# Two-layer decoder: windowed attention, gated linear attention, feed-forward blocks, RMS norms

A Trainium2 kernel in raw Bass, and a series of changes to it. Each change is traced through the code, then its result is given.

The sync queue streams 189 weight blocks through the four slots of `wst`, and each block is split into a high part in `whi` and a low part in `wlo`, two ring slots each, counted by `w_split`. The tensor engine forms every product with a weight block as three float32r matmuls over these parts and the split activations (`xhi`, `xlo`, `hhi`, `hlo`), and counts finished blocks in `w_used`. The scalar and vector engines build the splits (with gpsimd for the weight blocks), the RMS sums, softmax, SiLU and gate terms, and read results out of the eight banks of `ps`. No scheduler is involved: every order between engines and loads comes from explicit semaphores, such as `lo_done`, `acc_done`, `norm_mm`, `std_done` and `tile_read`.

## The inputs

The reference program's inputs, by name, type and shape:

~~~text
x_prompt: float32 [1, 512, 1024]
x_sample: float32 [8, 8, 1024]
cache_k: float32 [1, 8, 128, 4, 64]
cache_v: float32 [1, 8, 128, 4, 64]
state_gla: float32 [1, 8, 4, 128, 256]
norm_mix: float32 [2, 1024]
norm_ffn: float32 [2, 1024]
norm_final: float32 [1024]
w_attn_in: float32 [1, 1024, 1536]
w_attn_out: float32 [1, 1024, 1024]
attn_sinks: float32 [1, 16]
w_gla_in: float32 [1, 1024, 3088]
w_gla_gate_up: float32 [1, 16, 512]
b_gla_gate: float32 [1, 512]
gla_out_norm: float32 [1, 256]
w_gla_out: float32 [1, 1024, 1024]
w_ffn_in: float32 [2, 1024, 5632]
w_ffn_out: float32 [2, 2816, 1024]
~~~

## The kernel

This version passes the check below. Parts that the changes do not touch are left out, as marked.

~~~python
from contextlib import ExitStack
import numpy as np
import concourse.bass as bass
from concourse import mybir
F32 = mybir.dt.float32
FR = mybir.dt.float32r
BF16 = mybir.dt.bfloat16
U8 = mybir.dt.uint8
WIDTH = {F32: 4, FR: 4, BF16: 2, U8: 1}
ALU = mybir.AluOpType
ACT = mybir.ActivationFunctionType
P = 128
D = 1024
KC = D // P
NP_TOK = 512
NB, NT = 8, 8
NS_TOK = NB * NT
N = NP_TOK + NS_TOK
H = N // 2
NQB = NP_TOK // P
TT = NQB + 1
WIN = 128
HD = 64
NKV, GRP = 4, 4
CTX = WIN + NT
GH, DK, DV = 4, 128, 256
CH = 64
NCH = NP_TOK // CH
FF = 2816
FC = FF // P
RANK = 16
EPS = 1e-6
NEG = -1.0e30
SLOPES = np.exp2(-8.0 * np.arange(1, NKV * GRP + 1, dtype=np.float32) / np.float32(NKV * GRP)).astype(np.float32)
B_V0, B_K, B_Q, B_O0 = 0, 2, 4, 12
B_F1 = [20, 121]
B_F2 = [64, 165]
B_VG, B_GATE, B_VG2, B_HEAD, B_O1 = 88, 92, 93, 97, 113
NBLK = 189
YS = 320
HI_PARTS = [(1, B_F1[0] + 2, True), (B_F1[0] + 2, B_F2[0] + 24, False),
            (B_F2[0] + 24, B_F1[1] + 2, True), (B_F1[1] + 2, NBLK, False)]
STAGE = 4
RING = 2
N_CONST, N_ATTC, N_GLAC = 10, 4, 4
class Tally:
    def __init__(self, sem, keys):
        self.sem = sem
        self.value = {k: i + 1 for i, k in enumerate(keys)}
        self.seen = 0
    def __getitem__(self, key):
        return self.value[key]
    def one(self, *key):
        self.seen += 1
        key = key[0] if len(key) == 1 else key
        assert self.value[key] == self.seen, (key, self.value[key], self.seen)
        return 1
class Chain:
    def __init__(self, eng, sem):
        self.eng, self.sem, self.n = eng, sem, 0
    def link(self, ins):
        self.n += 1
        ins.then_inc(self.sem, 1)
        self.eng.wait_ge(self.sem, self.n)
def tiles_in_order():
    out = [("K", 0), ("K", 1)] + [("Q", n) for n in range(8)] + [("gate", 0), ("q", 0), ("k", 0)]
    for h in range(GH):
        out += head_blocks(h)
    return out
def head_blocks(h):
    return [[("q", 1), ("k", 1), ("r", 0), ("r", 1)], [("q", 2), ("k", 2), ("r", 2), ("r", 3)],
            [("q", 3), ("k", 3), ("r", 4), ("r", 5)], [("r", 6), ("r", 7)]][h]
def gla_tensor_events():
    out = [("z", 0)]
    for h in range(GH):
        out += [("z", h + 1)] if h + 1 < GH else []
        out += [(w, h - 1) for w in ("y0", "y1", "ys")] if h else []
        out += [(w, h) for w in ("at", "ats", "ke", "kes", "u0", "u1", "u2", "u3", "o0", "o1", "os",
                                 "v0", "v1", "v2", "v3")]
    return out + [(w, GH - 1) for w in ("y0", "y1", "ys")]
def gla_vector_events():
    out = [(w, 0) for w in ("z", "la", "scan", "d1", "d2", "q1", "k1", "k2", "q2")]
    for h in range(GH):
        n = h + 1 < GH
        out += ([("yt", h - 1), ("lo", h - 1)] if h else []) + ([("z", h + 1)] if n else [])
        out += [(w, h) for w in ("at", "ats", "qm", "km")] + ([("la", h + 1), ("scan", h + 1)] if n else [])
        out += [("sa", h), ("sb", h)] + ([(w, h + 1) for w in ("d1", "d2", "q1", "k1", "k2")] if n else [])
        out += [(w, h) for w in ("v", "rs", "on")] + ([("q2", h + 1)] if n else [])
    return out + [("yt", GH - 1), ("lo", GH - 1)]
def gla_scalar_events():
    out = [(w, 0) for w in ("abs", "exp", "ln", "e1", "e2", "ek", "dec", "e3")]
    for h in range(GH):
        n = h + 1 < GH
        out += ([("hi", h - 1)] if h else []) + ([(w, h + 1) for w in ("abs", "exp", "ln")] if n else [])
        out += [("ke", h)] + ([(w, h + 1) for w in ("e1", "e2", "ek", "dec")] if n else [])
        out += [(w, h) for w in ("og", "sq", "rt")] + ([("e3", h + 1)] if n else [])
    return out + [("hi", GH - 1)]
def raw(ap):
    return ap.bitcast(F32)
def build(nc, io):
    with ExitStack() as es:
        def sem(name):
            return es.enter_context(nc.semaphore(name))
        arena = es.enter_context(nc.sbuf_tensor("arena", [P, 212800], U8))
        here = [16512]
        def at(name, off, shape, dt=F32):
            return nc.alloc_sbuf_tensor_at(name, shape, dt, offset=off)
        def take(nbytes):
            off = here[0]
            here[0] += (nbytes + 31) // 32 * 32
            return off
        def sb(name, shape, dt=F32):
            return at(name, take(int(np.prod(shape[1:])) * WIDTH[dt]), shape, dt)
        x = sb("x", [P, KC, N])
# ... lines 115 to 153 left out
        QT = at("QT", r1, [P, 8, N])
        KT = at("KT", r1 + 18432, [P, 2, N])
        V = at("V", r1 + 23040, [P, TT, 256])
        OS = at("OS", r1 + 28160, [P, 2, 256])
# ... lines 158 to 163 left out
        SC = at("SC", tail + 8192, [P, 2, 2, 260])
        silr = at("silr", hhi_at, [P, KC, N])
        QK = at("QK", hlo_at, [P, KC, N])
        VG = at("VG", r1, [P, TT, D])
# ... lines 168 to 175 left out
        AT = at("AT", r2 + 9216, [P, TT, P])
        S = at("S", r2 + 11776, [P, NCH, DV])
# ... lines 178 to 181 left out
        S0 = at("S0", tail + 2304, [P, NB, DV])
        cm = at("cm", tail + 10496, [P, 4 * P], U8)
        cms = at("cms", tail + 11008, [NS_TOK, NS_TOK], U8)
        eye8 = at("eye8", tail + 11072, [P, NB, NB])
        scanm = at("scanm", tail + 11328, [P, N], BF16)
        QS = sq
        gd = sq
        junk = acc
        ps = es.enter_context(nc.psum_tensor("ps", [P, 8, 512], F32))
        s_x = [sem(f"x_loaded{c}") for c in range(KC)]
        s_gain = sem("gains_loaded")
        s_const = sem("constants_loaded")
        s_attc = sem("attention_tables_loaded")
        s_glac = sem("gla_tables_loaded")
        s_out = sem("outputs_stored")
        arrived = [sem(f"weights_arrived{i}") for i in range(STAGE)]
        zeroed = sem("zero_written")
        hi_split = sem("weights_hi_split")
        act_split = sem("weights_hi_split_by_scalar")
        w_split = sem("weights_split")
# ... lines 202 to 224 left out
        def pair(b):
            return ps[:, b:b + 2, 0:H]
        def cols(t, c):
            return t[:, c, :].rearrange("p (a n) -> p a n", a=2)
        def halves(t):
            return t[:, :].rearrange("p (a n) -> p a n", a=2)
        @block.sync
        def _(sp):
            w = io["w_blocks"]
            sp.dma_start(wst[:, 0, :], w[0]).then_inc(arrived[0], 16)
            for n in range(1, STAGE):
                if n == 2:
                    for c in range(2, KC):
                        sp.dma_start(x[:, c, :], io["x"][:, c, :]).then_inc(s_x[c], 16)
                sp.dma_start(wst[:, n, :], w[n]).then_inc(arrived[n], 16)
                if n == 2:
                    consts = (("epsc", epsc), ("mean1", mean1), ("ident", ident), ("sinkp", sinkp), ("sinks", sinks),
                              ("bm", bm), ("bgate", bgate), ("gnorm", gnorm), ("wup", wup), ("km1", km1))
                    assert len(consts) == N_CONST
                    for name, t in consts:
                        sp.dma_start(t[tuple(slice(None) for _ in t.shape)], io[name]).then_inc(s_const, 16)
            def load(n, slot):
                sp.wait_ge(w_split, n - (STAGE - 1))
                sp.dma_start(wst[:, slot, :], w[n]).then_inc(arrived[slot], 16)
            with sp.Fori(1, NBLK // STAGE) as r:
                for slot in range(STAGE):
                    load(r * STAGE + slot, slot)
            for n in range(NBLK // STAGE * STAGE, NBLK):
                load(n, n % STAGE)
            for c in range(KC):
                sp.wait_ge(y_done, c + 1)
                sp.dma_start(io["y"][:, c, :], x[:, c, :]).then_inc(s_y, 16)
            sp.wait_ge(s_y, 16 * KC)
        @block.gpsimd
        def _(pool):
            def split(n, slot, laps, first, own, k):
                if own:
                    pool.wait_ge(arrived[slot], 16 * laps)
                    if not first:
                        pool.wait_ge(w_used, n - (RING - 1))
                    nc.gpsimd.tensor_tensor(whi[:, slot % RING, :], wst[:, slot, :], zero[:, :].broadcast_to([P, 1024]),
                                            ALU.add).then_inc(hi_split, 1)
                pool.wait_ge(hi_split if own else act_split, k)
                nc.gpsimd.tensor_tensor(wlo[:, slot % RING, :], wst[:, slot, :], raw(whi[:, slot % RING, :]),
                                        ALU.subtract).then_inc(w_split, 1)
            nc.gpsimd.memset(zero[:, :], 0.0).then_inc(zeroed, 1)
            pool.wait_ge(zeroed, 1)
            done = {True: 0, False: 0}
            for n0, n1, own in HI_PARTS:
                k0 = done[own] + 1
                laps = (n1 - n0) // STAGE
                head = range(n0, n0 + STAGE) if n0 < STAGE else ()
                if n0 < STAGE:
                    pool.wait_ge(w_split, n0)
                for n in head:
                    split(n, n % STAGE, n // STAGE + 1, n < RING, own, k0 + n - n0)
                m0 = n0 + len(head)
                laps = (n1 - m0) // STAGE
                with pool.Fori(0, laps) as r:
                    for j in range(STAGE):
                        n = m0 + j
                        split(r * STAGE + n, n % STAGE, r + (n // STAGE + 1), False, own, r * STAGE + (k0 + n - n0))
                for n in range(m0 + laps * STAGE, n1):
                    split(n, n % STAGE, n // STAGE + 1, False, own, k0 + n - n0)
                done[own] += n1 - n0
        @block.tensor
        def _(pe):
            mm = nc.tensor.matmul
            def three(out, stat, mov, start, stop):
                mm(out, stat[0], mov[0], start=start, stop=False)
                mm(out, stat[0], mov[1], start=False, stop=False)
                return mm(out, stat[1], mov[0], start=False, stop=stop)
            def feature_block(b, slot, src, c0, nch, first, last, fresh=None, part=None):
                lo, hi = part or (0, nch)
                for c in range(lo, hi):
                    if fresh is not None:
                        pe.wait_ge(lo_done, KC * fresh + c + 1)
                    w = slice(c * P, (c + 1) * P)
                    for a in range(2):
                        s = slice(a * H, (a + 1) * H)
                        ins = three(ps[:, b + a, 0:H], (whi[:, slot, w], wlo[:, slot, w]),
                                    (src[0][:, c0 + c, s], src[1][:, c0 + c, s]),
                                    first and c == 0, last and c == nch - 1)
                return ins
            xs, hs = (xhi, xlo), (hhi, hlo)
            def tile(n, b, src, before=None):
                pe.wait_ge(w_split, n + 1)
                if before is not None:
                    pe.wait_ge(tile_read.sem, tile_read[before])
                feature_block(b, n % RING, src, 0, KC, True, True).then_inc(w_used, 1)
            def norm_sums(k, b, columns):
                if k == 0:
                    pe.wait_ge(s_const, 16 * N_CONST)
                pe.wait_ge(acc_done, KC * (k + 1))
                for a in range(2):
                    ins = mm(ps[:, b + a, 0:H], mean1[:, :], acc[:, a * H:(a + 1) * H], start=True, stop=True)
                if columns:
                    for t in range(TT):
                        m = min(P, N - t * P)
                        ins = mm(ps[0:m, 2, 2 * t:2 * t + 2], acc[:, t * P:t * P + m], mean1[:, 0:2],
                                 start=True, stop=True)
                ins.then_inc(norm_mm, 1)
            def v_blocks(n0, nblk, width, fresh=None, norm_before=None):
                per = KC // nblk
                for i in range(nblk):
                    n = n0 + i
                    pe.wait_ge(w_split, n + 1)
                    for c in range(per):
                        k = i * per + c
                        if fresh is not None:
                            pe.wait_ge(lo_done, KC * fresh + k + 1)
                        if k == norm_before:
                            norm_sums(fresh, 0, True)
                        w = slice(c * width, (c + 1) * width)
                        for t in range(TT):
                            m = min(P, N - t * P)
                            tok = slice(t * P, t * P + m)
                            ins = three(ps[0:m, 3 + t, 0:width], (xhi[:, k, tok], xlo[:, k, tok]),
                                        (whi[:, n % RING, w], wlo[:, n % RING, w]), k == 0, k == KC - 1)
                    ins.then_inc(w_used, 1)
            v_blocks(B_V0, 2, 256, fresh=0, norm_before=KC - 1)
            pe.wait_ge(std_done, 1)
            tile(B_K, 0, xs)
            pe.wait_ge(v_read.sem, v_read[0, 0])
            tile(B_K + 1, 2, xs)
            tile(B_Q, 0, xs, before=("K", 0))
            pe.wait_ge(v_read.sem, v_read[0, TT - 1])
            pe.wait_ge(tile_read.sem, tile_read["K", 1])
            def scores(s):
                par = s % 2
# ... lines 355 to 416 left out
            def turn_out(s):
                par = s % 2
                pe.wait_ge(os_done, s - 31)
                if s >= 34:
                    pe.wait_ge(o_lo, 8 + s - 33)
                for t in range(2):
                    ins = mm(ps[:, par, t * P:(t + 1) * P], OS[:, par, t * P:(t + 1) * P], ident[:, :],
                             start=True, stop=True, is_transpose=True)
                ins.then_inc(ot_done, 1)
            for s in range(43):
                n, i = divmod(s, NQB)
                if n + 1 < 8:
                    blk = B_Q + n + 1
                    if i == 0:
                        pe.wait_ge(w_split, blk + 1)
                        pe.wait_ge(tile_read.sem, tile_read["Q", n])
                    ins = feature_block(0, blk % RING, xs, 0, KC, True, True, part=(2 * i, 2 * i + 2))
# ... lines 434 to 448 left out
            def ffn(l):
                k = 2 * l + 1
                pe.wait_ge(w_split, B_F1[l] + 1)
                pe.wait_ge(x_new, KC * k - 1)
                feature_block(0, B_F1[l] % RING, xs, 0, KC, True, True, fresh=k).then_inc(w_used, 1)
                norm_sums(k, 4, False)
                pe.wait_ge(w_split, B_F1[l] + 2)
                pe.wait_ge(x_new, KC * k)
                feature_block(2, (B_F1[l] + 1) % RING, xs, 0, KC, True, True).then_inc(w_used, 1)
                with pe.Fori(1, FC) as f:
                    for u in range(2):
                        pe.wait_ge(w_split, f * 2 + (B_F1[l] + u + 1))
                        pe.wait_ge([g_read, u_read][u][l], f)
                        feature_block(2 * u, (B_F1[l] + u) % RING, xs, 0, KC, True, True).then_inc(w_used, 1)
                def down(m, odd, first):
                    if first:
                        pe.wait_ge([g_read, u_read][odd][l], FC)
                    else:
                        pe.wait_ge(d_mul[l], m - 1)
                    for j, nch in enumerate((8, 8, 6)):
                        n = m * 3 + (B_F2[l] + j)
                        pe.wait_ge(w_split, n + 1)
                        if first and not odd and j == 0:
                            pe.wait_ge(h_lo[l], FC - 1)
                        if first and not odd and j == 2:
                            pe.wait_ge(h_lo[l], FC)
                        feature_block(2 * odd, (B_F2[l] + 3 * odd + j) % RING, hs, 8 * j, nch, j == 0,
                                      j == 2).then_inc(w_used, 1)
                for m in range(2):
                    down(m, m, True)
                with pe.Fori(1, KC // 2) as r:
                    for odd in range(2):
                        down(r * 2 + odd, odd, False)
            ffn(0)
            pe.wait_ge(x_new, 16)
            v_blocks(B_VG, 4, 512, fresh=2, norm_before=6)
            pe.wait_ge(std_done, 3)
            tile(B_GATE, 0, xs)
            pe.wait_ge(v_read.sem, v_read[1, TT - 1])
            v_blocks(B_VG2, 4, 512)
            tile(B_HEAD, 0, xs, before=("gate", 0))
            pe.wait_ge(v_read.sem, v_read[2, TT - 1])
            def gate_pre(h):
                if h == 0:
                    pe.wait_ge(s_glac, 16 * N_GLAC)
                else:
                    pe.wait_ge(gv.sem, gv["on", h - 2] if h > 1 else gv["z", 0])
                for a in range(2):
                    ins = mm(ps[:, 4 + a, 0:H], wup[:, h, :], gd[0:RANK, a * H:(a + 1) * H], start=True, stop=True)
                ins.then_inc(gp.sem, gp.one("z", h))
# ... lines 499 to 516 left out
            def state_updates(h):
                pe.wait_ge(ga.sem, ga["ke", h])
                pe.wait_ge(gv.sem, gv["ats", h])
                for u, (b, c) in enumerate(((6, 0), (7, 1), (4, 4), (5, 5))):
                    for i in range(2):
                        r = slice(CH * (c % 2), CH * (c % 2) + CH)
                        ins = mm(ps[:, b, i * DV:(i + 1) * DV], ke[r, (c + 2 * i) // 2, :],
                                 VG[r, (c + 2 * i) // 2, h * DV:(h + 1) * DV], start=True, stop=True)
                    ins.then_inc(gp.sem, gp.one(f"u{u}", h))
# ... lines 526 to 547 left out
            def sequence_updates(h):
                pe.wait_ge(gv.sem, gv["km", h])
                for i, b in enumerate((5, 6, 7, 4)):
                    if i == 1:
                        pe.wait_ge(ga.sem, ga["og", h])
                    for e in range(2):
                        ins = mm(ps[:, b, e * DV:(e + 1) * DV], km[:, 2 * i + e, :],
                                 VG[0:NS_TOK, NQB, h * DV:(h + 1) * DV], start=True, stop=True)
                    ins.then_inc(gp.sem, gp.one(f"v{i}", h))
# ... lines 557 to 571 left out
            def project_out(m, c0, c1):
                if c0 == 0:
                    pe.wait_ge(w_split, B_O1 + m + 1)
                    pe.wait_ge(tile_read.sem, tile_read[last_in[2 * m]])
                pe.wait_ge(gv.sem, gv["lo", (c1 - 1) // 2])
                ins = feature_block(2 * m, (B_O1 + m) % RING, hs, 0, KC, True, True, part=(c0, c1))
                if c1 == KC:
                    ins.then_inc(w_used, 1)
# ... lines 580 to 612 left out
        def _(dve):
            chain = Chain(dve, v_chain)
            tt, ts, stt = nc.vector.tensor_tensor, nc.vector.tensor_scalar, nc.vector.scalar_tensor_tensor
            def at_chunk(m):
                return m if isinstance(m, int) else bass.ds(m, 1)
            def chunk(t, m):
                return t[:, m, :] if isinstance(m, int) else t[:, bass.ds(m, 1), :]
            def gain(k, m):
                return gains[:, k, m:m + 1] if isinstance(m, int) else gains[:, k, bass.ds(m, 1)]
            def prepare(k, m, first=False):
                if k < 4:
                    dve.wait_ge(hi_done, m + (KC * k + 1))
                    stt(chunk(xlo, m), chunk(x, m), gain(k, m), raw(chunk(xhi, m)), ALU.mult,
                        ALU.subtract).then_inc(lo_done, 1)
                dve.wait_ge(sq_done, m + (KC * k + 1))
                if first:
                    if k:
                        dve.wait_ge(norm_mm, k)
                    nc.vector.tensor_copy(acc[:, :], sq[:, :]).then_inc(acc_done, 1)
                else:
                    dve.wait_ge(acc_done, m + KC * k)
                    tt(acc[:, :], acc[:, :], sq[:, :], ALU.add).then_inc(acc_done, 1)
            def inv_rms(k, columns):
                dve.wait_ge(std_done, k + 1)
                ins = nc.vector.reciprocal(rbc[:, :], std[:, :])
                if columns:
                    nc.vector.reciprocal(rcol[:, 0:NQB], scol[:, 0:NQB])
                    ins = nc.vector.reciprocal(rcol[0:NS_TOK, NQB:TT], scol[0:NS_TOK, NQB:TT])
                ins.then_inc(rbc_done, 1)
                dve.wait_ge(rbc_done, k + 1)
            def read_values(part, last_block, dst, c0, width):
                dve.wait_ge(w_used, last_block + 1)
                for t in range(TT):
                    m = min(P, N - t * P)
                    ts(dst[0:m, t, c0:c0 + width], ps[0:m, 3 + t, 0:width], rcol[0:m, t:t + 1], None,
                       ALU.mult).then_inc(v_read.sem, v_read.one(part, t))
            def read_tile(key, n, b, dst, scale=None):
                dve.wait_ge(w_used, n + 1)
                ins = (tt(dst, pair(b), halves(rbc), ALU.mult) if scale is None else
                       stt(dst, pair(b), scale, halves(rbc), ALU.mult, ALU.mult))
                ins.then_inc(tile_read.sem, tile_read.one(*key))
            dve.wait_ge(arrived[0], 16)
            chain.link(nc.vector.tensor_copy(whi[:, 0, :], wst[:, 0, :]))
            tt(wlo[:, 0, :], wst[:, 0, :], raw(whi[:, 0, :]), ALU.subtract).then_inc(w_split, 1)
            dve.wait_ge(s_gain, 16)
            for m in range(KC):
                dve.wait_ge(s_x[m], 16)
                prepare(0, m, m == 0)
            dve.wait_ge(s_const, 16 * N_CONST)
            inv_rms(0, True)
            read_values(0, B_V0 + 1, V, 0, 256)
            for t in range(2):
                read_tile(("K", t), B_K + t, 2 * t, cols(KT, t))
            dve.wait_ge(s_attc, 16 * N_ATTC)
            dve.wait_ge(tile_read.sem, tile_read["K", 1])
            nc.vector.tensor_copy(ktx[:, :, :, WIN:CTX],
                                  KT[:, :, NP_TOK:N].rearrange("p t (b k) -> p t b k", b=NB)).then_inc(s_ktx, 1)
            read_tile(("Q", 0), B_Q, 0, cols(QT, 0), HD ** -0.5)
            def biased(s):
# ... lines 672 to 674 left out
                if s < 32:
# ... lines 676 to 683 left out
                    chain.link(ins)
                    ts(nm[:, par, :], mx[:, par, :], -1.0, None, ALU.mult).then_inc(sm_done, 1)
                else:
                    e = s % 2
                    nc.vector.tensor_copy(SC[:, par, 0, CTX:CTX + 1], sinks[:, e:e + 1])
                    dve.wait_ge(sc_done, s + 1)
                    chain.link(nc.vector.tensor_tensor_reduce(
                        SC[:, par, 0, 0:CTX], ps[:, 3 + 2 * par, 0:CTX], sbias[:, e, :],
                        1.0, sinks[:, e:e + 1], ALU.add, ALU.max, mx[:, par, 0:1]))
                    ts(nm[:, par, 0:1], mx[:, par, 0:1], -1.0, None, ALU.mult).then_inc(sm_done, 1)
            def probs(s):
                par = s % 2
# ... lines 696 to 702 left out
                else:
                    chain.link(nc.vector.reciprocal(rd[:, par, 0:1], dn[:, par, 0:1]))
                    chain.link(ts(SC[:, par, 0, 0:CTX], SC[:, par, 0, 0:CTX], rd[:, par, 0:1], None, ALU.mult))
                    tt(pn[:, par, :, :], SC[:, par, 0, WIN:CTX].unsqueeze(1).to_broadcast([P, NB, NT]),
                       bm[:, (s - 32) // 2, :].unsqueeze(2).to_broadcast([P, NB, NT]), ALU.mult).then_inc(pr_done, 1)
            def sample_views(s, t):
                e, pb = s % 2, (s - 32) // 2
                q = slice(HD * e, HD * e + HD)
                src = ps[q, s % 2, t * P:(t + 1) * P].rearrange("p (b g j k) -> p g b j k", b=2, g=2, j=GRP)[:, t]
                tok = slice(NP_TOK + 2 * NT * pb, NP_TOK + 2 * NT * (pb + 1))
                return src, [o[q, GRP * t:GRP * (t + 1), tok].rearrange("p j (b k) -> p b j k", b=2)
                             for o in (hhi, hlo)]
            for s in range(43):
# ... lines 716 to 730 left out
                if s >= 5 and (s - 5) % NQB == 0 and (s - 5) // NQB < 8:
                    n = (s - 5) // NQB
                    dve.wait_ge(o_hi, n + 1)
                    tt(hlo[:, n, 0:NP_TOK], ps[:, 2, :], raw(hhi[:, n, 0:NP_TOK]), ALU.subtract).then_inc(o_lo, 1)
                if s >= 34 and s < 42:
                    dve.wait_ge(pv_done, s - 1)
                    if s >= 36:
                        dve.wait_ge(ot_done, s - 35)
                    nc.vector.tensor_copy(OS[:, s % 2, :], ps[:, 2, 0:256]).then_inc(os_done, 1)
                if s >= 35:
                    dve.wait_ge(o_hi, 8 + s - 34)
# ... lines 742 to 745 left out
            def add_projection(b0, k, m):
                dve.wait_ge(w_used, b0 + m + 1)
                tt(cols(x, m), pair(2 * (m % 2)), cols(x, m), ALU.add).then_inc(x_new, 1)
                prepare(k, m, m == 0)
            for m in range(KC):
                add_projection(B_O0, 1, m)
            def ffn(l):
                k = 2 * l + 1
                inv_rms(k, False)
                def hidden(f, first):
                    dve.wait_ge(w_used, f * 2 + (B_F1[l] + 1))
                    if not first:
                        dve.wait_ge(silu_done[l], f)
                    tt(halves(gs), pair(0), halves(rbc), ALU.mult).then_inc(g_read[l], 1)
                    dve.wait_ge(w_used, f * 2 + (B_F1[l] + 2))
                    dve.wait_ge(silu_done[l], f + 1)
                    tt(halves(h32), pair(2), halves(sg), ALU.mult).then_inc(u_read[l], 1)
                    dve.wait_ge(h_hi[l], f + 1)
                    tt(chunk(hlo, f), h32[:, :], raw(chunk(hhi, f)), ALU.subtract).then_inc(h_lo[l], 1)
                hidden(0, True)
                with dve.Fori(1, FC) as f:
                    hidden(f, False)
                def down(m, odd, first):
                    dve.wait_ge(w_used, m * 3 + (B_F2[l] + 3))
                    tt(halves(gs), pair(2 * odd), halves(rbc), ALU.mult).then_inc(d_mul[l], 1)
                    dve.wait_ge(d_mul[l], m + 1)
                    tt(chunk(x, m), gs[:, :], chunk(x, m), ALU.add).then_inc(x_new, 1)
                    prepare(k + 1, m, first and not odd)
                for m in range(2):
                    down(m, m, True)
                with dve.Fori(1, KC // 2) as r:
                    for odd in range(2):
                        down(r * 2 + odd, odd, False)
# ... lines 779 to 783 left out
            tt(gd[0:RANK, :].rearrange("p (a n) -> p a n", a=2), ps[0:RANK, 0:2, 0:H],
               rbc[0:RANK, :].rearrange("p (a n) -> p a n", a=2),
               ALU.mult).then_inc(tile_read.sem, tile_read.one("gate", 0))
            read_values(2, B_HEAD - 1, VG, 512, 512)
            dve.wait_ge(s_glac, 16 * N_GLAC)
            nc.vector.tensor_copy(cm[:, :], q1[:, 0:NQB * P])
            nc.vector.tensor_copy(cms[:, :], k1[0:NS_TOK, 0:NS_TOK])
            chain.link(nc.vector.tensor_copy(scanm[:, :], q2[:, :]))
            def prompt_view(t):
                return t[:, 0:NP_TOK].rearrange("p (c k) -> p c k", k=CH)
            def sample_view(t):
                return t[:, NP_TOK:N].rearrange("p (c k) -> p c k", k=NT)
            def sig(ins, key, h):
                ins.then_inc(gv.sem, gv.one(key, h))
            def gates(h):
                dve.wait_ge(gp.sem, gp["z", h])
                if h >= 2:
                    dve.wait_ge(gv.sem, gv["lo", h - 2])
                ts(halves(t1), pair(4), bgate[:, h:h + 1], None, ALU.add).then_inc(gv.sem, gv.one("z", h))
            def decay(h):
                dve.wait_ge(ga.sem, ga["ln", h])
                stt(t1[:, :], t1[:, :], 0.0, t2[:, :], ALU.min, ALU.subtract).then_inc(gv.sem, gv.one("la", h))
                dve.wait_ge(gv.sem, gv["la", h])
                nc.vector.tensor_tensor_scan(bb[:, h % 2, :], scanm[:, :], t1[:, :], 0.0, ALU.mult,
                                             ALU.add).then_inc(gv.sem, gv.one("scan", h))
            def decayed(h):
# ... lines 810 to 818 left out
                dve.wait_ge(ga.sem, ga["e1", h])
                tt(q1[:, :], q1[:, :], QK[:, 2 * h, :], ALU.mult).then_inc(gv.sem, gv.one("q1", h))
                dve.wait_ge(ga.sem, ga["e2", h])
                tt(k1[:, :], k1[:, :], QK[:, 2 * h + 1, :], ALU.mult).then_inc(gv.sem, gv.one("k1", h))
                dve.wait_ge(ga.sem, ga["ek", h])
                tt(k2[:, :], k2[:, :], QK[:, 2 * h + 1, :], ALU.mult).then_inc(gv.sem, gv.one("k2", h))
            def carried(h):
                dve.wait_ge(ga.sem, ga["e3", h])
                tt(q2[:, :], q2[:, :], QK[:, 2 * h, :], ALU.mult).then_inc(gv.sem, gv.one("q2", h))
            def read_block(key, n, b):
                kind, i = key
# ... lines 830 to 893 left out
            def sequence_states(h):
                dve.wait_ge(gp.sem, gp["v3", h])
                for b in range(NB):
                    ins = stt(S0[:, b, :], S0[:, b, :], dcol[:, h % 2, 8 + b:9 + b],
                              ps[:, (5, 6, 7, 4)[b // 2], (b % 2) * DV:(b % 2 + 1) * DV], ALU.mult, ALU.add)
                sig(ins, "v", h)
# ... lines 900 to 940 left out
            for m in range(KC):
                stt(x[:, m, :], x[:, m, :], gains[:, 4, m:m + 1], rbc[:, :], ALU.mult, ALU.mult).then_inc(y_done, 1)
        @block.scalar
        def _(act):
            chain = Chain(act, a_chain)
            fn = nc.scalar.activation
            def chunk(t, m):
                return t[:, m, :] if isinstance(m, int) else t[:, bass.ds(m, 1), :]
            def gain(k, m):
                return gains[:, k, m:m + 1] if isinstance(m, int) else gains[:, k, bass.ds(m, 1)]
            def prepare(k, m, first=False):
                if k:
                    act.wait_ge(x_new, m + (KC * (k - 1) + 1))
                if k < 4:
                    fn(chunk(xhi, m), chunk(x, m), ACT.Copy, scale=gain(k, m)).then_inc(hi_done, 1)
                if k or not first:
                    act.wait_ge(acc_done, m + KC * k)
                fn(sq[:, :] if isinstance(m, int) else sq[:, :].unsqueeze(1), chunk(x, m),
                   ACT.Square).then_inc(sq_done, 1)
            def rms(k, b, columns):
                act.wait_ge(norm_mm, k + 1)
                ins = fn(halves(std), pair(b), ACT.Sqrt, bias=epsc[:, :])
                if columns:
                    fn(scol[:, 0:NQB], ps[:, 2, 0:2 * NQB].rearrange("p (t e) -> p t e", e=2)[:, :, 0], ACT.Sqrt,
                       bias=epsc[:, :])
                    ins = fn(scol[0:NS_TOK, NQB:TT], ps[0:NS_TOK, 2, 2 * NQB:2 * NQB + 1], ACT.Sqrt,
                             bias=epsc[0:NS_TOK, :])
                ins.then_inc(std_done, 1)
            act.dma_start(gains[:, :, :], io["gains"]).then_inc(s_gain, 16)
            for c in range(2):
                act.dma_start(x[:, c, :], io["x"][:, c, :]).then_inc(s_x[c], 16)
            act.wait_ge(s_gain, 16)
            for m in range(KC):
                act.wait_ge(s_x[m], 16)
                prepare(0, m, m == 0)
            act.wait_ge(s_const, 16 * N_CONST)
            rms(0, 0, True)
            for dst, name in ((ktx[:, :, :, 0:WIN], "ktx"), (bias[:, :, :], "bias"), (sbias[:, :, :], "sbias"),
                              (Vc[:, :, :], "vc")):
                act.dma_start(dst, io[name]).then_inc(s_attc, 16)
            act.dma_start(io["k_kept"], io["k_cache"][:, NT:WIN, :]).then_inc(s_out, 16)
            act.dma_start(io["v_kept"], io["v_cache"][:, NT:WIN, :]).then_inc(s_out, 16)
            act.wait_ge(tile_read.sem, tile_read["K", 1])
            act.dma_start(io["k_new"], KT[:, :, NP_TOK - WIN:N]).then_inc(s_out, 16)
            act.dma_start(io["v_new"][0:P, :], V[:, NQB - 1, :]).then_inc(s_out, 16)
            act.dma_start(io["v_new"][P:P + NS_TOK, :], V[0:NS_TOK, NQB, :]).then_inc(s_out, 16)
            def exps(s):
                par = s % 2
                act.wait_ge(sm_done, s + 1)
                if s < 32:
                    c0 = 0 if s % NQB else P
                    for hd in range(2):
# ... lines 993 to 1011 left out
            for s in range(43):
# ... lines 1013 to 1016 left out
                if s >= 5 and (s - 5) % NQB == 0 and (s - 5) // NQB < 8:
                    n = (s - 5) // NQB
                    act.wait_ge(pv_done, NQB * (n + 1))
                    fn(hhi[:, n, 0:NP_TOK], ps[:, 2, :], ACT.Copy).then_inc(o_hi, 1)
                if s >= 35:
                    act.wait_ge(ot_done, s - 34)
# ... lines 1023 to 1032 left out
            def ffn(l):
                k = 2 * l + 1
                rms(k, 4, False)
                def hidden(f, first):
                    act.wait_ge(g_read[l], f + 1)
                    if not first:
                        act.wait_ge(u_read[l], f)
                    fn(sg[:, :], gs[:, :], ACT.Silu).then_inc(silu_done[l], 1)
                    act.wait_ge(u_read[l], f + 1)
                    fn(chunk(hhi, f), h32[:, :] if isinstance(f, int) else h32[:, :].unsqueeze(1),
                       ACT.Copy).then_inc(h_hi[l], 1)
                n0 = B_F1[l] + 2
                def split(j, r=0):
                    n = n0 + j
                    act.wait_ge(arrived[n % STAGE], (r + (n // STAGE + 1)) * 16)
                    act.wait_ge(w_used, r * STAGE + (n - (RING - 1)))
                    fn(whi[:, n % RING, :], wst[:, n % STAGE, :], ACT.Copy).then_inc(act_split, 1)
                for f in range(2):
                    split(2 * f)
                    hidden(f, f == 0)
                    split(2 * f + 1)
                with act.Fori(1, FC // 2) as r:
                    for f in range(2):
                        split(2 * f, r)
                        hidden(r * 2 + f, False)
                        split(2 * f + 1, r)
                for m in range(KC):
                    for j in range(3 if m < KC - 1 else 1):
                        split(2 * FC + 3 * m + j)
                    prepare(k + 1, m, m == 0)
# ... lines 1063 to 1065 left out
            for dst, name in ((q1[:, 0:NQB * P], "cm"), (k1[0:NS_TOK, 0:NS_TOK], "cms"), (q2[:, :], "scanm"),
                              (eye8[:, :, :], "eye8")):
                act.dma_start(dst, io[name]).then_inc(s_glac, 16)
            act.dma_start(S0[:, :, :], io["s0"][0]).then_inc(s_s0in, 16)
            rms(2, 0, True)
            def log_term(h):
                act.wait_ge(gv.sem, gv["z", h])
                fn(t2[:, :], t1[:, :], ACT.Abs).then_inc(ga.sem, ga.one("abs", h))
                act.wait_ge(ga.sem, ga["abs", h])
                fn(t2[:, :], t2[:, :], ACT.Exp, scale=-1.0).then_inc(ga.sem, ga.one("exp", h))
                act.wait_ge(ga.sem, ga["exp", h])
                fn(t2[:, :], t2[:, :], ACT.Ln, bias=1.0).then_inc(ga.sem, ga.one("ln", h))
            def decays(h):
                b, g = bb[:, h % 2, :], 1.0 / 16.0
                if h:
                    act.wait_ge(gp.sem, gp["kes", h - 1])
                act.wait_ge(gv.sem, gv["d1", h])
                fn(q1[:, :], t1[:, :], ACT.Exp, scale=g).then_inc(ga.sem, ga.one("e1", h))
                fn(k1[:, :], t1[:, :], ACT.Exp, scale=-g).then_inc(ga.sem, ga.one("e2", h))
                act.wait_ge(gv.sem, gv["d2", h])
                fn(k2[:, :], t2[:, :], ACT.Exp, scale=g).then_inc(ga.sem, ga.one("ek", h))
                fn(dcol[:, h % 2, 0:8], b[:, CH - 1:NP_TOK:CH], ACT.Exp, scale=g)
                fn(dcol[:, h % 2, 8:16], b[:, NP_TOK + NT - 1:N:NT], ACT.Exp, scale=g
                   ).then_inc(ga.sem, ga.one("dec", h))
            def decay_in(h):
                if h:
                    act.wait_ge(gp.sem, gp["o1", h - 1])
                    act.wait_ge(gv.sem, gv["qm", h - 1])
                fn(q2[:, :], bb[:, h % 2, :], ACT.Exp, scale=1.0 / 16.0).then_inc(ga.sem, ga.one("e3", h))
            log_term(0)
            decays(0)
            decay_in(0)
            def output_hi(h):
                act.wait_ge(gv.sem, gv["yt", h])
                for d, y in enumerate((t1, t2)):
                    ins = fn(hhi[:, 2 * h + d, :], y[:, :], ACT.Copy)
                ins.then_inc(ga.sem, ga.one("hi", h))
            def turned_keys(h):
                if h:
                    act.wait_ge(gp.sem, gp["v3", h - 1])
                act.wait_ge(gp.sem, gp["ke", h])
                fn(ke[:, 0:NQB, :], ps[:, 4, :].rearrange("p (t k) -> p t k", k=P), ACT.Copy)
                act.wait_ge(gp.sem, gp["kes", h])
                fn(ke[0:NS_TOK, NQB, :], ps[0:NS_TOK, 5, 0:P], ACT.Copy).then_inc(ga.sem, ga.one("ke", h))
            def outputs(h):
                for o in range(2):
                    act.wait_ge(gp.sem, gp[f"o{o}", h])
                    fn(og[:, 2 * o:2 * o + 2, :], ps[:, 6 + o, :].rearrange("p (t k) -> p t k", k=DV), ACT.Copy)
                act.wait_ge(gp.sem, gp["os", h])
                fn(og[0:NS_TOK, NQB, :], ps[0:NS_TOK, 4, 0:DV], ACT.Copy).then_inc(ga.sem, ga.one("og", h))
                act.wait_ge(ga.sem, ga["og", h])
                for t in range(TT):
# ... lines 1118 to 1124 left out
                fn(ss[0:NS_TOK, 1, NQB:TT], ss[0:NS_TOK, 0, NQB:TT], ACT.Sqrt, scale=1.0 / DV,
                   bias=epsc[0:NS_TOK, :]).then_inc(ga.sem, ga.one("rt", h))
            for h in range(GH):
                ahead = head_blocks(h)
# ... lines 1129 to 1163 left out
def tables():
# ... lines 1165 to 1182 left out
    t["cm"] = np.tile(((s // CH == q // CH) & (s <= q)).astype(f), (1, 4))
# ... lines 1184 to 1190 left out
def tiles_of(w):
    k = w.shape[1] // P
    return w.reshape(w.shape[0] // P, P, k, P).transpose(2, 1, 0, 3)
def weight_blocks(w_attn_in, w_attn_out, w_gla_in, w_gla_out, w_ffn_in, w_ffn_out):
    out = []
    def add(a):
        a = np.ascontiguousarray(a).reshape(a.shape[0], P, -1)
        if a.shape[2] < 1024:
            a = np.concatenate([a, np.zeros((a.shape[0], P, 1024 - a.shape[2]), a.dtype)], 2)
        out.append(a)
    def moving(w, per):
        add(w.reshape(KC // per, per, P, w.shape[1]).transpose(0, 2, 1, 3))
    def ffn(l):
        g, u = tiles_of(w_ffn_in[l][:, :FF]), tiles_of(w_ffn_in[l][:, FF:])
        add(np.stack([g, u], 1).reshape(2 * FC, P, KC * P))
        d = np.concatenate([w_ffn_out[l], np.zeros((2 * P, D), w_ffn_out.dtype)], 0)
        add(d.reshape(3, KC, P, KC, P).transpose(3, 0, 2, 1, 4).reshape(3 * KC, P, KC * P))
# ... lines 1208 to 1224 left out
def by_feature(a):
    a = np.moveaxis(a, -1, 0)
    return np.moveaxis(a.reshape((KC, P) + a.shape[1:]), 0, 1)
def kernel(x_prompt, x_sample, cache_k, cache_v, state_gla, norm_mix, norm_ffn, norm_final,
# ... lines 1229 to 1254 left out
    io = {k: nc.dram_tensor(k + "_in", v.shape, mybir.dt.from_np(v.dtype), kind="ExternalInput").ap()
# ... lines 1256 to 1259 left out
    for k, shape in outs.items():
        io[k] = nc.dram_tensor(k + "_out", shape, F32, kind="ExternalOutput").ap()
# ... lines 1262 to 1267 left out
    def window(kept, new):
        return heads(np.concatenate([kept, new[WIN:].reshape(NB, NT, 256)], 1))
# ... lines 1270 to 1275 left out
~~~

## The check

Each version is built for the chip and then run in the instruction-level simulator with its race detector on. The run must end, and the outputs must be finite and agree with the reference within bounds. A version can fail by a data race (a PSUM bank conflict among them), a semaphore race, a deadlock, NaN or inf, wrong values, a read of memory that it has not written, or a refusal by the build. The simulator fills memory that was never written with NaN and refuses most reads of bytes that still belong to an earlier tile.

## Change 1, to the kernel above

~~~diff
--- before.py
+++ after.py
@@ -237,12 +237,6 @@
                     for c in range(2, KC):
                         sp.dma_start(x[:, c, :], io["x"][:, c, :]).then_inc(s_x[c], 16)
                 sp.dma_start(wst[:, n, :], w[n]).then_inc(arrived[n], 16)
-                if n == 2:
-                    consts = (("epsc", epsc), ("mean1", mean1), ("ident", ident), ("sinkp", sinkp), ("sinks", sinks),
-                              ("bm", bm), ("bgate", bgate), ("gnorm", gnorm), ("wup", wup), ("km1", km1))
-                    assert len(consts) == N_CONST
-                    for name, t in consts:
-                        sp.dma_start(t[tuple(slice(None) for _ in t.shape)], io[name]).then_inc(s_const, 16)
             def load(n, slot):
                 sp.wait_ge(w_split, n - (STAGE - 1))
                 sp.dma_start(wst[:, slot, :], w[n]).then_inc(arrived[slot], 16)
@@ -313,8 +307,6 @@
                     pe.wait_ge(tile_read.sem, tile_read[before])
                 feature_block(b, n % RING, src, 0, KC, True, True).then_inc(w_used, 1)
             def norm_sums(k, b, columns):
-                if k == 0:
-                    pe.wait_ge(s_const, 16 * N_CONST)
                 pe.wait_ge(acc_done, KC * (k + 1))
                 for a in range(2):
                     ins = mm(ps[:, b + a, 0:H], mean1[:, :], acc[:, a * H:(a + 1) * H], start=True, stop=True)
@@ -324,7 +316,7 @@
                         ins = mm(ps[0:m, 2, 2 * t:2 * t + 2], acc[:, t * P:t * P + m], mean1[:, 0:2],
                                  start=True, stop=True)
                 ins.then_inc(norm_mm, 1)
-            def v_blocks(n0, nblk, width, fresh=None, norm_before=None):
+            def v_blocks(n0, nblk, width, fresh=None):
                 per = KC // nblk
                 for i in range(nblk):
                     n = n0 + i
@@ -333,8 +325,6 @@
                         k = i * per + c
                         if fresh is not None:
                             pe.wait_ge(lo_done, KC * fresh + k + 1)
-                        if k == norm_before:
-                            norm_sums(fresh, 0, True)
                         w = slice(c * width, (c + 1) * width)
                         for t in range(TT):
                             m = min(P, N - t * P)
@@ -342,7 +332,9 @@
                             ins = three(ps[0:m, 3 + t, 0:width], (xhi[:, k, tok], xlo[:, k, tok]),
                                         (whi[:, n % RING, w], wlo[:, n % RING, w]), k == 0, k == KC - 1)
                     ins.then_inc(w_used, 1)
-            v_blocks(B_V0, 2, 256, fresh=0, norm_before=KC - 1)
+            v_blocks(B_V0, 2, 256, fresh=0)
+            pe.wait_ge(s_const, 16 * N_CONST)
+            norm_sums(0, 0, True)
             pe.wait_ge(std_done, 1)
             tile(B_K, 0, xs)
             pe.wait_ge(v_read.sem, v_read[0, 0])
@@ -481,7 +473,8 @@
                         down(r * 2 + odd, odd, False)
             ffn(0)
             pe.wait_ge(x_new, 16)
-            v_blocks(B_VG, 4, 512, fresh=2, norm_before=6)
+            v_blocks(B_VG, 4, 512, fresh=2)
+            norm_sums(2, 0, True)
             pe.wait_ge(std_done, 3)
             tile(B_GATE, 0, xs)
             pe.wait_ge(v_read.sem, v_read[1, TT - 1])
@@ -973,13 +966,18 @@
             for m in range(KC):
                 act.wait_ge(s_x[m], 16)
                 prepare(0, m, m == 0)
-            act.wait_ge(s_const, 16 * N_CONST)
-            rms(0, 0, True)
+            consts = (("epsc", epsc), ("mean1", mean1), ("ident", ident), ("sinkp", sinkp),
+                      ("sinks", sinks), ("bm", bm), ("bgate", bgate), ("gnorm", gnorm), ("wup", wup), ("km1", km1))
+            for name, t in consts:
+                act.dma_start(t[tuple(slice(None) for _ in t.shape)], io[name]).then_inc(s_const, 16)
+            assert len(consts) == N_CONST
             for dst, name in ((ktx[:, :, :, 0:WIN], "ktx"), (bias[:, :, :], "bias"), (sbias[:, :, :], "sbias"),
                               (Vc[:, :, :], "vc")):
                 act.dma_start(dst, io[name]).then_inc(s_attc, 16)
             act.dma_start(io["k_kept"], io["k_cache"][:, NT:WIN, :]).then_inc(s_out, 16)
             act.dma_start(io["v_kept"], io["v_cache"][:, NT:WIN, :]).then_inc(s_out, 16)
+            act.wait_ge(s_const, 16 * N_CONST)
+            rms(0, 0, True)
             act.wait_ge(tile_read.sem, tile_read["K", 1])
             act.dma_start(io["k_new"], KT[:, :, NP_TOK - WIN:N]).then_inc(s_out, 16)
             act.dma_start(io["v_new"][0:P, :], V[:, NQB - 1, :]).then_inc(s_out, 16)
~~~

The constant loads move from the sync queue to the scalar queue, the attention-table loads move ahead of `rms(0, 0, True)`, and `norm_sums` runs after `v_blocks` rather than inside it. Two things are to be checked: whether every wait on `s_const`, `norm_mm` and `std_done` can be met in the new order, and whether `ktx`, `bias`, `sbias` and `Vc` own free bytes at their earlier loads.

`s_const` gets ten loads of 16 on the scalar queue, behind eight calls of `prepare(0, m, m == 0)`. Those calls wait for `s_gain`, `s_x` and `acc_done`; the vector engine's matching calls wait for `hi_done` and `sq_done`, and its own `s_const` wait follows its loop. `v_blocks(B_V0, 2, 256, fresh=0)` needs `w_split` 1 and 2 and `lo_done` 1 to 8, none of them a constant. So `s_const` reaches 160, `norm_sums(0, 0, True)` gives `norm_mm` 1, and `rms(0, 0, True)`, still ahead of the wait for `tile_read["K", 1]`, gives `std_done` 1. For `k` 2, the norm count that `prepare` waits for is `norm_mm` 2, given in `ffn(0)`.

In the kernel above the last wait before the table loads was `norm_mm` 1, while `xhi`, `xlo`, `x`, `gains`, the constants, `zero`, `wst`, `whi`, `wlo` were still to be read and `V`, `KT`, `QT` to be written. Their bytes lie outside all of these. In SBUF that wait guarded just `acc` and `sq`, whose printed second names are `junk`, `QS` and `gd`, none a table. The earlier loads write free bytes.

Verdict: it passes the check.

Result: the version passed the check.

## Change 2, on top of change 1

~~~diff
--- before.py
+++ after.py
@@ -38,11 +38,11 @@
 B_VG, B_GATE, B_VG2, B_HEAD, B_O1 = 88, 92, 93, 97, 113
 NBLK = 189
 YS = 320
-HI_PARTS = [(1, B_F1[0] + 2, True), (B_F1[0] + 2, B_F2[0] + 24, False),
+HI_PARTS = [(0, B_F1[0] + 2, True), (B_F1[0] + 2, B_F2[0] + 24, False),
             (B_F2[0] + 24, B_F1[1] + 2, True), (B_F1[1] + 2, NBLK, False)]
 STAGE = 4
 RING = 2
-N_CONST, N_ATTC, N_GLAC = 10, 4, 4
+N_CONST, N_ATTC, N_GLAC = 11, 4, 4
 class Tally:
     def __init__(self, sem, keys):
         self.sem = sem
@@ -188,8 +188,7 @@
         gd = sq
         junk = acc
         ps = es.enter_context(nc.psum_tensor("ps", [P, 8, 512], F32))
-        s_x = [sem(f"x_loaded{c}") for c in range(KC)]
-        s_gain = sem("gains_loaded")
+        s_x = [sem("x_loaded0"), sem("x_loaded1")]
         s_const = sem("constants_loaded")
         s_attc = sem("attention_tables_loaded")
         s_glac = sem("gla_tables_loaded")
@@ -231,11 +230,7 @@
         @block.sync
         def _(sp):
             w = io["w_blocks"]
-            sp.dma_start(wst[:, 0, :], w[0]).then_inc(arrived[0], 16)
-            for n in range(1, STAGE):
-                if n == 2:
-                    for c in range(2, KC):
-                        sp.dma_start(x[:, c, :], io["x"][:, c, :]).then_inc(s_x[c], 16)
+            for n in range(STAGE):
                 sp.dma_start(wst[:, n, :], w[n]).then_inc(arrived[n], 16)
             def load(n, slot):
                 sp.wait_ge(w_split, n - (STAGE - 1))
@@ -267,11 +262,9 @@
             for n0, n1, own in HI_PARTS:
                 k0 = done[own] + 1
                 laps = (n1 - n0) // STAGE
-                head = range(n0, n0 + STAGE) if n0 < STAGE else ()
-                if n0 < STAGE:
-                    pool.wait_ge(w_split, n0)
+                head = range(n0, n0 + STAGE) if n0 == 0 else ()
                 for n in head:
-                    split(n, n % STAGE, n // STAGE + 1, n < RING, own, k0 + n - n0)
+                    split(n, n % STAGE, 1, n < RING, own, k0 + n - n0)
                 m0 = n0 + len(head)
                 laps = (n1 - m0) // STAGE
                 with pool.Fori(0, laps) as r:
@@ -613,10 +606,6 @@
             def gain(k, m):
                 return gains[:, k, m:m + 1] if isinstance(m, int) else gains[:, k, bass.ds(m, 1)]
             def prepare(k, m, first=False):
-                if k < 4:
-                    dve.wait_ge(hi_done, m + (KC * k + 1))
-                    stt(chunk(xlo, m), chunk(x, m), gain(k, m), raw(chunk(xhi, m)), ALU.mult,
-                        ALU.subtract).then_inc(lo_done, 1)
                 dve.wait_ge(sq_done, m + (KC * k + 1))
                 if first:
                     if k:
@@ -625,6 +614,10 @@
                 else:
                     dve.wait_ge(acc_done, m + KC * k)
                     tt(acc[:, :], acc[:, :], sq[:, :], ALU.add).then_inc(acc_done, 1)
+                if k < 4:
+                    dve.wait_ge(hi_done, m + (KC * k + 1))
+                    stt(chunk(xlo, m), chunk(x, m), gain(k, m), raw(chunk(xhi, m)), ALU.mult,
+                        ALU.subtract).then_inc(lo_done, 1)
             def inv_rms(k, columns):
                 dve.wait_ge(std_done, k + 1)
                 ins = nc.vector.reciprocal(rbc[:, :], std[:, :])
@@ -644,14 +637,11 @@
                 ins = (tt(dst, pair(b), halves(rbc), ALU.mult) if scale is None else
                        stt(dst, pair(b), scale, halves(rbc), ALU.mult, ALU.mult))
                 ins.then_inc(tile_read.sem, tile_read.one(*key))
-            dve.wait_ge(arrived[0], 16)
-            chain.link(nc.vector.tensor_copy(whi[:, 0, :], wst[:, 0, :]))
-            tt(wlo[:, 0, :], wst[:, 0, :], raw(whi[:, 0, :]), ALU.subtract).then_inc(w_split, 1)
-            dve.wait_ge(s_gain, 16)
+            for i in range(2):
+                dve.wait_ge(s_x[i], 16)
+            dve.wait_ge(s_const, 16 * N_CONST)
             for m in range(KC):
-                dve.wait_ge(s_x[m], 16)
                 prepare(0, m, m == 0)
-            dve.wait_ge(s_const, 16 * N_CONST)
             inv_rms(0, True)
             read_values(0, B_V0 + 1, V, 0, 256)
             for t in range(2):
@@ -944,12 +934,12 @@
             def prepare(k, m, first=False):
                 if k:
                     act.wait_ge(x_new, m + (KC * (k - 1) + 1))
-                if k < 4:
-                    fn(chunk(xhi, m), chunk(x, m), ACT.Copy, scale=gain(k, m)).then_inc(hi_done, 1)
                 if k or not first:
                     act.wait_ge(acc_done, m + KC * k)
                 fn(sq[:, :] if isinstance(m, int) else sq[:, :].unsqueeze(1), chunk(x, m),
                    ACT.Square).then_inc(sq_done, 1)
+                if k < 4:
+                    fn(chunk(xhi, m), chunk(x, m), ACT.Copy, scale=gain(k, m)).then_inc(hi_done, 1)
             def rms(k, b, columns):
                 act.wait_ge(norm_mm, k + 1)
                 ins = fn(halves(std), pair(b), ACT.Sqrt, bias=epsc[:, :])
@@ -959,14 +949,10 @@
                     ins = fn(scol[0:NS_TOK, NQB:TT], ps[0:NS_TOK, 2, 2 * NQB:2 * NQB + 1], ACT.Sqrt,
                              bias=epsc[0:NS_TOK, :])
                 ins.then_inc(std_done, 1)
-            act.dma_start(gains[:, :, :], io["gains"]).then_inc(s_gain, 16)
-            for c in range(2):
-                act.dma_start(x[:, c, :], io["x"][:, c, :]).then_inc(s_x[c], 16)
-            act.wait_ge(s_gain, 16)
-            for m in range(KC):
-                act.wait_ge(s_x[m], 16)
-                prepare(0, m, m == 0)
-            consts = (("epsc", epsc), ("mean1", mean1), ("ident", ident), ("sinkp", sinkp),
+            for i in range(2):
+                c = slice(i * KC // 2, (i + 1) * KC // 2)
+                act.dma_start(x[:, c, :], io["x"][:, c, :]).then_inc(s_x[i], 16)
+            consts = (("gains", gains), ("epsc", epsc), ("mean1", mean1), ("ident", ident), ("sinkp", sinkp),
                       ("sinks", sinks), ("bm", bm), ("bgate", bgate), ("gnorm", gnorm), ("wup", wup), ("km1", km1))
             for name, t in consts:
                 act.dma_start(t[tuple(slice(None) for _ in t.shape)], io[name]).then_inc(s_const, 16)
@@ -977,6 +963,10 @@
             act.dma_start(io["k_kept"], io["k_cache"][:, NT:WIN, :]).then_inc(s_out, 16)
             act.dma_start(io["v_kept"], io["v_cache"][:, NT:WIN, :]).then_inc(s_out, 16)
             act.wait_ge(s_const, 16 * N_CONST)
+            for m in range(KC):
+                if m % (KC // 2) == 0:
+                    act.wait_ge(s_x[m // (KC // 2)], 16)
+                prepare(0, m, m == 0)
             rms(0, 0, True)
             act.wait_ge(tile_read.sem, tile_read["K", 1])
             act.dma_start(io["k_new"], KT[:, :, NP_TOK - WIN:N]).then_inc(s_out, 16)
~~~

Block 0's split moves to gpsimd, `x` arrives in two halves, `gains` joins the constants, and both `prepare` functions do the square work before the hi/lo split. Two things are to be checked: whether `hi_split` and `w_split` reach each awaited count only after the block it stands for is written, and whether the reordered waits on `sq_done`, `acc_done` and `hi_done` can all be met.

The part `(0, B_F1[0] + 2, True)` gives `head` blocks 0 to 3 with `k` 1 to 4. Each block's add raises `hi_split` to `n + 1`, the subtract waits for that count, and it alone raises `w_split`. Blocks 0 and 1 need no ring wait; blocks 2 and 3 wait for `w_used` 1 and 2. `done[True]` becomes 22, so block 88 starts at `k` 23. The Trainium skill's GPSIMD page states that a core starts its next instruction once its own share is finished, and that an instruction completes when all eight cores are done; increments therefore come in block order.

In `prepare(k, m)` the scalar engine's square waits for `acc_done` `m + KC * k`, which the vector engine raises in its preceding call, ahead of that call's own `hi_done` wait. The scalar `Copy` follows with no further wait, so `hi_done` rises and the vector `stt` proceeds. At `first` with `k` above 0, `norm_mm` `k` comes from the previous norm. `x` and `gains` are covered by two one-load semaphores and by `s_const` at 176, whose eleven loads precede every scalar wait.

Verdict: it passes the check.

Result: the version passed the check.

## Change 3, on top of change 1

~~~diff
--- before.py
+++ after.py
@@ -188,7 +188,7 @@
         gd = sq
         junk = acc
         ps = es.enter_context(nc.psum_tensor("ps", [P, 8, 512], F32))
-        s_x = [sem(f"x_loaded{c}") for c in range(KC)]
+        s_x = [sem(f"x_loaded{i}") for i in range(2)]
         s_gain = sem("gains_loaded")
         s_const = sem("constants_loaded")
         s_attc = sem("attention_tables_loaded")
@@ -235,7 +235,7 @@
             for n in range(1, STAGE):
                 if n == 2:
                     for c in range(2, KC):
-                        sp.dma_start(x[:, c, :], io["x"][:, c, :]).then_inc(s_x[c], 16)
+                        sp.dma_start(x[:, c, :], io["x"][:, c, :]).then_inc(s_x[c % 2], 16)
                 sp.dma_start(wst[:, n, :], w[n]).then_inc(arrived[n], 16)
             def load(n, slot):
                 sp.wait_ge(w_split, n - (STAGE - 1))
@@ -649,7 +649,7 @@
             tt(wlo[:, 0, :], wst[:, 0, :], raw(whi[:, 0, :]), ALU.subtract).then_inc(w_split, 1)
             dve.wait_ge(s_gain, 16)
             for m in range(KC):
-                dve.wait_ge(s_x[m], 16)
+                dve.wait_ge(s_x[m % 2], 16 * (m // 2 + 1))
                 prepare(0, m, m == 0)
             dve.wait_ge(s_const, 16 * N_CONST)
             inv_rms(0, True)
@@ -964,7 +964,7 @@
                 act.dma_start(x[:, c, :], io["x"][:, c, :]).then_inc(s_x[c], 16)
             act.wait_ge(s_gain, 16)
             for m in range(KC):
-                act.wait_ge(s_x[m], 16)
+                act.wait_ge(s_x[m % 2], 16 * (m // 2 + 1))
                 prepare(0, m, m == 0)
             consts = (("epsc", epsc), ("mean1", mean1), ("ident", ident), ("sinkp", sinkp),
                       ("sinks", sinks), ("bm", bm), ("bgate", bgate), ("gnorm", gnorm), ("wup", wup), ("km1", km1))
~~~

The eight `s_x` semaphores become two, shared by even and odd chunks of `x`, and the vector and scalar engines wait for rising multiples of 16. Two things are to be checked: whether `s_x[m % 2]` at `16 * (m // 2 + 1)` proves that chunk `m` itself has landed, and whether the loads from both queues bring each semaphore to its last awaited count.

`s_x[0]` now collects chunks 0, 2, 4 and 6. Chunk 0 is loaded by the scalar queue's `act.dma_start(x[:, c, :], io["x"][:, c, :])`; chunks 2, 4 and 6 come from the sync queue, under `if n == 2`, and no wait stands before them there. For `m` 0 the scalar engine waits for `s_x[0]` at 16. The sync queue's load of chunk 2 adds 16 to the same semaphore and can land first, with chunk 0 still on its way.

Even one queue would not separate them: the Trainium skill's page "DMA: Bandwidth & Descriptors" states that each SDMA engine taking part in a load posts its own +1, and that two loads in flight on one semaphore can fill a count between them. So 16 on `x_loaded0` does not stand for chunk 0, and `prepare(0, 0, True)` can read `x[:, 0, :]` before it has landed.

The last counts can be reached: four loads give 64 on each semaphore, and `m` 6 and 7 wait for 64. The totals close, but the scalar engine's first wait is met by either of two queues, which is a semaphore race.

Verdict: it fails with a semaphore race.

Result: the version failed with a semaphore race.

~~~text
SemaphoreRace: Activation (I-6808) waits for semaphore $100 x_loaded0 >= 16, which can be met by Activation (I-6804) (incremented it to 16) and also by SP (I-124) (incremented it to 64): on hardware the wait may pass after either.
~~~

## Change 4, to the kernel above

~~~diff
--- before.py
+++ after.py
@@ -342,7 +342,9 @@
                             ins = three(ps[0:m, 3 + t, 0:width], (xhi[:, k, tok], xlo[:, k, tok]),
                                         (whi[:, n % RING, w], wlo[:, n % RING, w]), k == 0, k == KC - 1)
                     ins.then_inc(w_used, 1)
-            v_blocks(B_V0, 2, 256, fresh=0, norm_before=KC - 1)
+            v_blocks(B_V0, 2, 256, fresh=0)
+            pe.wait_ge(s_const, 16 * N_CONST)
+            norm_sums(0, 0, True)
             pe.wait_ge(std_done, 1)
             tile(B_K, 0, xs)
             pe.wait_ge(v_read.sem, v_read[0, 0])
~~~

The first `v_blocks` call drops `norm_before`, and `norm_sums(0, 0, True)` follows it behind an extra wait on `s_const`. Two things are to be checked: whether all of `v_blocks` for `B_V0` can finish without `norm_mm` or `std_done` having advanced, and whether `norm_sums` in its new place leaves the sums in `ps` banks 3 to 7 intact until `read_values` takes them.

`v_blocks` for `B_V0` waits for `w_split` 1 and 2 and `lo_done` 1 to 8. The vector engine splits block 0 after `arrived[0]`, and gpsimd splits block 1 after `w_split` 1 and `arrived[1]`. `lo_done` comes from `prepare(0, m, m == 0)`, which exchanges `hi_done`, `sq_done` and `acc_done` with the scalar engine and skips `norm_mm` at `k` 0. The vector engine's `std_done` wait is in `inv_rms(0, True)`, behind all eight calls. So both blocks finish first. With `norm_before` at `None`, `k == norm_before` is never true, and `norm_sums` runs once for `k` 0; its `s_const` count of 160 comes from ten sync-queue loads that no wait precedes.

`norm_sums(0, 0, True)` writes banks 0, 1 and 2, while the values stand in banks 3 to 7. The Trainium skill's PSUM page limits a starting matmul's clearing to its own bank, and there to bits. `tile(B_K, 0, xs)` then writes banks 0 and 1 after `std_done` 1. Bank 3 is next written by `tile(B_K + 1, 2, xs)`, behind `v_read[0, 0]`; the scores follow `v_read[0, TT - 1]`. `read_values` finds its sums intact.

Verdict: it passes the check.

Result: the version passed the check.
